# A change to a kernel

A Trainium2 kernel in Tile. Each change is traced through the code before it is run; then its result is given, and at the end why.

## The inputs

From the reference program:

~~~python
D_MODEL = 1024
BATCH = 1
SEQ = 1024
DEPTH = 1
D_MIX = D_MODEL
HGRN_WIDTH = D_MIX // 2
RET_WIDTH = D_MIX - HGRN_WIDTH
HGRN_HEADS = 4
HGRN_DK = HGRN_WIDTH // HGRN_HEADS
HGRN_DV = HGRN_WIDTH // HGRN_HEADS
RET_HEADS = 4
RET_DK = RET_WIDTH // RET_HEADS
RET_DV = RET_WIDTH // RET_HEADS
CHUNK = 64
ROPE_BASE = 10000.0
PROJ_SIZES = (HGRN_HEADS * HGRN_DK, HGRN_HEADS * HGRN_DK, HGRN_HEADS * HGRN_DV, HGRN_HEADS * HGRN_DV,
              RET_HEADS * RET_DK, RET_HEADS * RET_DK, RET_HEADS * RET_DV, RET_HEADS * RET_DV)
D_PROJ = sum(PROJ_SIZES)
N_GROUPS = 4
EXPERTS_PER_GROUP = 8
N_EXPERTS = N_GROUPS * EXPERTS_PER_GROUP
TOP_K = 2
D_EXPERT = D_MODEL // 2
MOE_BLOCK = 128
DEEPNORM_ALPHA = (2.0 * DEPTH) ** 0.25
DEEPNORM_BETA = (8.0 * DEPTH) ** -0.25
LN_EPS = 1e-5
kernel_name = "hymba_style_hgrn2_retention_hmoe_deepnorm_adaln"
~~~

The reference program's inputs, by name, type and shape:

~~~text
x: float32 [1, 1024, 1024]
c: float32 [1, 1024]
positions: int32 [1, 1024]
w_ada: float32 [1, 1024, 6144]
b_ada: float32 [1, 6144]
w_in: float32 [1, 1024, 4096]
w_out: float32 [1, 1024, 1024]
hgrn_lb: float32 [2, 512]
hgrn_norm_w: float32 [1, 512]
ret_norm_w: float32 [1, 512]
post_ln1_w: float32 [1, 1024]
post_ln1_b: float32 [1, 1024]
w_rg: float32 [1, 1024, 4]
b_rg: float32 [1, 4]
w_re: float32 [1, 1024, 32]
b_re: float32 [1, 32]
w_gate: float32 [1, 32, 1024, 512]
w_up: float32 [1, 32, 1024, 512]
w_down: float32 [1, 32, 512, 1024]
post_ln2_w: float32 [1, 1024]
post_ln2_b: float32 [1, 1024]
~~~

## The kernel

This version passes the check below. Parts that the changes do not touch are left out, as marked.

~~~python
import math
from contextlib import ExitStack
from itertools import zip_longest
import concourse.bass as bass
import concourse.tile as tile
from concourse import mybir
from concourse._compat import with_exitstack
from concourse.masks import make_identity
FT = mybir.dt.float32
FR = mybir.dt.float32r
BF = mybir.dt.bfloat16
I32 = mybir.dt.int32
AF = mybir.ActivationFunctionType
OP = mybir.AluOpType
AX = mybir.AxisListType
LNEXP = "natural_log_exp_and_others"
NSTAT = 3
# ... lines 18 to 20 left out
LOADS = ((24, 14), (10 ** 6, 11))
U0 = 9
# ... lines 23 to 30 left out
):
    nc = tc.nc
    T = x.shape[1]
    D = x.shape[2]
    NT = T // 128
    KT = D // 128
    NE = w_gate.shape[1]
    NG = 4
    EPG = NE // NG
# ... lines 40 to 44 left out
    consts = ctx.enter_context(tc.tile_pool(name="consts", bufs=1))
# ... lines 46 to 52 left out
    def pc(name="pc"):
        return psum.tile([128, 512], FT, name=name, tag="pc", bufs=4)
# ... lines 55 to 62 left out
    ident = consts.tile([128, 128], FT, name="ident")
# ... lines 64 to 67 left out
    pcol = consts.tile([128, 1], FT, name="pcol")
    nc.gpsimd.iota(pcol, pattern=[[0, 1]], base=0, channel_multiplier=1,
                   allow_small_or_imprecise_dtypes=True)
# ... lines 71 to 169 left out
    def x_norm(n):
# ... lines 171 to 173 left out
        t0, t1 = xv(n), xv(n + 1)
# ... lines 175 to 178 left out
    def split(raw, name, eng=nc.vector):
        hi, lo = stile(FR, name + "h"), stile(FR, name + "l")
        nc.scalar.activation(hi, raw, AF.Copy)
        eng.tensor_tensor(lo, raw, hi.bitcast(FT), op=OP.subtract)
        return hi, lo
# ... lines 184 to 216 left out
    def hX(half, a, kt):
        key = half, a, kt // 4
        if key not in hs_t:
# ... lines 220 to 222 left out
    with tc.tile_pool(name="pA", bufs=1) as pA:
# ... lines 224 to 311 left out
    with tc.tile_pool(name="pB", bufs=1) as pB:
        def t512(tag, bufs=1, dt=FT):
# ... lines 314 to 392 left out
        def hgrn_exp(u):
            h = u["hh"]
            s1, kp, qp = u["s1"], u["kp"], u["qp"]
# ... lines 396 to 560 left out
        def o_transposed(n, ot):
            for s in range(2):
                ps = pp()
                for j in range(4):
                    kt = 4 * s + j
                    src = ot[:, kt * 128:(kt + 1) * 128] if kt < 7 else ogl[:, n // 4, n % 4, :]
# ... lines 567 to 574 left out
        with tc.manual_schedule(engines={mybir.EngineType.Activation}):
            for n in range(17):
# ... lines 577 to 631 left out
                if n == 15:
                    oT.append(oT_tile(0))
                    ot0 = stile(FT, "ot0")[:, :D - 128]
                    nc.sync.dma_start(ot0, o_s[0][0:128, :D - 128])
                prev = u
    accx.close()
    lgp = ctx.enter_context(tc.tile_pool(name="lgp", bufs=1, reuse_waits="tile"))
    NV = NT * NE
    def rpl(name, shape, dt=FT):
        return lgp.tile(shape, dt, name=name)
    desc8 = rpl("desc8", [128, 8])
    trib = rpl("trib", [128, 128], BF)
    oneb = rpl("oneb", [128, 128], BF)
    iot = rpl("iot", [128, 128])
    iob = rpl("iob", [128, 128], BF)
    tok = rpl("tok", [128, NT, 2], BF)
    ROW = [rpl(f"row{i}", [128, NT, 128], BF) for i in range(2)]
# ... lines 649 to 651 left out
    def route_consts():
        nc.gpsimd.iota(desc8, pattern=[[-1, 8]], base=8, channel_multiplier=0, allow_small_or_imprecise_dtypes=True)
        nc.gpsimd.tensor_scalar(trib, jp, 0.0, None, op0=OP.is_gt)
        nc.gpsimd.memset(oneb, 1.0)
        nc.gpsimd.iota(iot, pattern=[[1, 128]], base=0, channel_multiplier=0, allow_small_or_imprecise_dtypes=True)
        nc.gpsimd.tensor_scalar(iob, iot, 0.0, None, op0=OP.add)
        nc.gpsimd.iota(tok[:, :, 0], pattern=[[128, NT]], base=-4096, channel_multiplier=0,
                       allow_small_or_imprecise_dtypes=True)
        nc.gpsimd.iota(tok[:, :, 1], pattern=[[0, NT]], base=0, channel_multiplier=1,
# ... lines 661 to 667 left out
    room = [(128,)] * NSTAT + [r for n, r in ROOM for _ in range(n)]
    singles = [o for o in range(NSTAT, NE) if len(room[o]) == 1]
    doubles = [o for o in range(NSTAT, NE) if len(room[o]) == 2]
    order = list(range(NSTAT)) + singles
    for j, o in enumerate(doubles):
        order.insert(NSTAT + DFIRST + DSTEP * j, o)
    xg1 = rpl("xg1", [128, D])
    eid = lgp.tile([1, NE], I32, name="eid")
    class Stream:
        def __init__(self):
            self.seq, self.at, self.raw, self.hl, self.reg = [], {}, [], [], {}
            for b in range(NE + 1):
                for m, p in ((0, b), (1, b), (2, b - 1)):
                    if 0 <= p < NE:
                        self.at[p, m] = len(self.seq)
                        self.seq += [(p, m, 0), (p, m, 1)]
        def load(self, k, dma=nc.sync):
            while len(self.raw) <= min(k, len(self.seq) - 1):
                b, m, i = self.seq[len(self.raw)]
                e = order[b]
                if e >= NSTAT:
                    if b not in self.reg:
                        self.reg[b] = nc.values_load(eid[0:1, e:e + 1], engines=[mybir.EngineType.SP],
                                                     min_val=0, max_val=NE - 1)
                    e = self.reg[b]
                raw = stile(FT, "mraw")
                dma.dma_start(raw, wstat[m][bass.ds(e, 1), :, i, :].rearrange("o p d -> (o p) d"))
                self.raw.append(raw)
        def split(self, k, eng=nc.vector):
# ... lines 697 to 710 stand in the diff
    Ms = [m.rearrange("p c g i -> p c (g i)") for m in M]
    rk = rpl("rk", [128, NT, NE])
    cnt = rpl("cnt", [128, NE])
    gparts = rpl("gparts", [128, 2, NT, 3], BF)
    def gate_parts(r, dst, src):
        nc.vector.tensor_copy(dst[0], src)
        nc.vector.tensor_sub(r, src, dst[0])
# ... lines 718 to 720 left out
    def match(Pm, io, v, c0, c1):
        for c in range(c0, c1):
            nc.vector.tensor_scalar(Pm[:, c, :], io[:, :Pm.shape[2]], v[:, c], None, op0=OP.is_equal)
# ... lines 724 to 728 left out
    def gather(gix, xg):
        nc.gpsimd.indirect_dma_start(
            out=xg, out_offset=None, in_=h_s[:, :],
            in_offset=bass.IndirectOffsetOnAxis(ap=gix, axis=0),
            bounds_check=T - 1, oob_is_err=False)
    def table(dst, fact, o0, o1):
        for i in range(2):
            for c in range(NT):
                nc.tensor.matmul(dst, ROW[i][:, c, :], fact[i][:, c, :, o0:o1],
                                 start=(i + c == 0), stop=(i == 1 and c == NT - 1))
    def rank_of(c0, c1):
        cs = slice(c0, c1)
        n = c1 - c0
        tm = [pC.tile([128, n, NE], FT, name=f"tm{i}", tag=("pm", "rem")[i], bufs=1) for i in range(2)]
        for i in range(2):
            nc.vector.tensor_mul(tm[i], Ms[i][:, cs], rk[:, cs])
        for i in range(2):
            nc.vector.tensor_reduce(rank[i][:, cs], tm[i], axis=AX.X, op=OP.add)
        for i in range(2):
            row_of(i, cs)
        for i in range(2):
            facts_of(fact_s[i][:, cs], tok[:, cs], Ms[i][:, cs, :NSTAT])
    def row_of(i, cs):
        n = cs.stop - cs.start
        nc.vector.tensor_tensor(ROW[i][:, cs], iob[:, None, :].to_broadcast([128, n, 128]),
                                rank[i][:, cs].unsqueeze(2).to_broadcast([128, n, 128]), op=OP.is_equal)
    def facts_of(dst, src, m):
# ... lines 756 to 762 stand in the diff
    def bc(ap, k):
        return ap.unsqueeze(2).to_broadcast([128, ap.shape[1], k])
    def route_choice(c0, c1):
        n = c1 - c0
        cs = slice(c0, c1)
        def first_max(src, k, name):
            m = rtile(name + "m", [n])
            nc.vector.tensor_reduce(m, src, axis=AX.X, op=OP.max)
            oh = rtile(name + "oh", [n, k])
            nc.vector.tensor_tensor(oh, src, bc(m, k), op=OP.is_equal)
            nc.vector.tensor_mul(oh, oh, desc8[:, None, 8 - k:].to_broadcast([128, n, k]))
            km = rtile(name + "k", [n])
            nc.vector.tensor_reduce(km, oh, axis=AX.X, op=OP.max)
            nc.vector.tensor_tensor(oh, oh, bc(km, k), op=OP.is_equal)
            return m, oh
        gm, ohg = first_max(gl[:, cs], NG, "g")
        em = rtile("em", [n, NG, EPG])
        nc.vector.tensor_mul(em, el[:, cs], ohg.unsqueeze(3).to_broadcast([128, n, NG, EPG]))
        es = rtile("es", [n, EPG])
        nc.vector.tensor_reduce(es, em.rearrange("p c g i -> p c i g"), axis=AX.X, op=OP.add)
        nc.vector.tensor_sub(gd[:, cs], gl[:, cs], bc(gm, NG))
        v1, oh1 = first_max(es, EPG, "a")
        nc.vector.scalar_tensor_tensor(es, oh1, -1e30, es, op0=OP.mult, op1=OP.add)
        v2, oh2 = first_max(es, EPG, "b")
        for i, oh in enumerate((oh1, oh2)):
            for g in range(NG):
# ... lines 789 to 827 stand in the diff
        if c0 == 0:
            for j in range(n):
                w = (n - j) * NE
                nc.tensor.matmul(prk[:, j * NE:n * NE], oneb if j else trib,
                                 Mb[:, :n - j].rearrange("p c e -> p (c e)"), start=(j == 0), stop=(j == n - 1),
                                 skip_group_check=True)
        else:
            for g in range(n + 1):
                pg = prk[:, g * NE:(g + 1) * NE]
                if g < n:
                    nc.tensor.matmul(pg, trib, Mb[:, c0 + g], start=True, stop=False)
                for c in range(g):
                    nc.tensor.matmul(pg, oneb, Mb[:, c0 + c], start=(g == n and c == 0), stop=False)
                nc.tensor.matmul(pg, oneb, Mbs, start=False, stop=True)
        return prk[:, :n * NE].rearrange("p (c e) -> p c e", c=n), prk[:, n * NE:(n + 1) * NE]
    def route_keep(c0, c1, prk):
        nc.vector.tensor_copy(rk[:, c0:c1], prk[0])
        if c0:
            nc.vector.tensor_copy(cnt, prk[1])
    def route_gates():
        nc.scalar.activation(gd, gd, AF.Exp)
        nc.scalar.activation(ee, ee, AF.Exp)
        pst = rtile("pst", [NT])
        nc.vector.tensor_reduce(pst, gd, axis=AX.X, op=OP.add)
        nc.vector.reciprocal(pst, pst)
        den = rtile("den", [NT])
        nc.vector.tensor_scalar(den, ee, 1.0, None, op0=OP.add)
        nc.vector.reciprocal(den, den)
        nc.vector.tensor_mul(gates[0], pst, den)
        nc.vector.tensor_mul(gates[1], gates[0], ee)
        for i in range(2):
            gate_parts(rtile("gr", [NT]), [gparts[:, i, :, k] for k in range(3)], gates[i])
    scope = ExitStack()
    with tc.tile_pool(name="pC", bufs=1, reuse_waits="tile") as pC:
        loads = {}
        def c_load(n):
            dma = nc.sync if n < 2 else nc.gpsimd
            ot = None
            if n:
                ot = pC.tile([128, D - 128], FT, name="ot", tag="ot", bufs=2)
                dma.dma_start(ot, o_s[n // 4][(n % 4) * 128:(n % 4 + 1) * 128, :D - 128])
            xt = pC.tile([128, D], FT, name="xt", tag="xt", bufs=2)
# ... lines 870 to 875 left out
        nc.sync.dma_start(rows[1], bcast_row(post_ln1_w[0], D))
        nc.sync.dma_start(rows[2], bcast_row(post_ln1_b[0], D))
        nc.sync.dma_start(rows[3], bcast_row(mod_s[2], D))
        nc.sync.dma_start(rows[0], bcast_row(mod_s[1], D))
        nc.gpsimd.memset(xg1, 0.0)
        lg = pC.tile([128, NT, 36], FT, name="lg")
        wrt = pC.tile([128, KT, 36], FT, name="wrt")
        brt = pC.tile([128, 36], FT, name="brt")
# ... lines 884 to 887 left out
        gl = lg[:, :, 0:NG]
        el = lg[:, :, NG:].rearrange("p c (g i) -> p c g i", g=NG)
        Mb = pC.tile([128, NT, NE], BF, name="Mb")
        Mbs = pC.tile([128, NE], BF, name="Mbs")
        gd = pC.tile([128, NT, NG], FT, name="gd")
        ee = pC.tile([128, NT], FT, name="ee")
        fact_s = [pC.tile([128, NT, 2, NSTAT], BF, name=f"fact_s{i}") for i in range(2)]
        hl0 = pC.tile([128, 2, NSTAT], FT, name="hl0")
        oT.append(oT_tile(1))
# ... lines 897 to 901 left out
        def c_mm(n, xt, at, fill=()):
            bb = n % 2
            t = pC.tile([128, D], FT, name="t", tag="t", bufs=2)
            py = [pp(), pp()]
            todo = [(s, kt, wa, xa) for s in range(2) for kt in range(KT) for wa, xa in PASSES]
            if n == NT - 1:
                todo.sort(key=lambda r: r[1] // 2)
            cnt_ = [0, 0]
            for s, kt, wa, xa in todo:
                sl = slice(s * 512, (s + 1) * 512)
                nc.tensor.matmul(py[s], oT[bb][:, xa, kt, :], gout[kt // 2][wa][:, kt % 2, sl],
                                 start=(cnt_[s] == 0), stop=(cnt_[s] == 3 * KT - 1))
                cnt_[s] += 1
                if cnt_[s] == 3 * KT:
                    nc.vector.scalar_tensor_tensor(t[:, sl], xt[:, sl], ALPHA, py[s], op0=OP.mult, op1=OP.add)
                now = sum(cnt_)
                if now in at:
                    at[now]()
                if fill and now >= F0 and (now - F0) % FS == 0:
                    next(fill, None)
            for _ in fill:
                pass
            return t
        def c_st1(t):
            m1 = pC.tile([128, 2], FT, name="m1", tag="m1", bufs=2)
            r1 = pC.tile([128, 1], FT, name="r1", tag="r1", bufs=2)
            ln_stats(pC, t, m1)
            rstd_of(r1, m1[:, 1:2])
            return m1, r1
        def c_ln1(t, m1, r1):
            nc.vector.scalar_tensor_tensor(t, t, m1[:, 0:1], rows[1], op0=OP.subtract, op1=OP.mult)
            nc.vector.scalar_tensor_tensor(t, t, r1, rows[2], op0=OP.mult, op1=OP.add)
        def c_st2(t):
            m2 = pC.tile([128, 2], FT, name="m2", tag="m2", bufs=2)
            r2 = pC.tile([128, 1], FT, name="r2", tag="r2", bufs=2)
            ln_stats(pC, t, m2)
            rstd_of(r2, m2[:, 1:2])
            return m2, r2
        def h_store(n):
            nc.sync.dma_start(h_s[n * 128:(n + 1) * 128, :], h2t[n])
# ... lines 942 to 948 stand in the diff
                nmr2 = pC.tile([128, 1], FT, name="nmr2", tag="nmr2", bufs=2)
                nc.vector.scalar_tensor_tensor(nmr2, m2[:, 0:1], -1.0, r2, op0=OP.mult, op1=OP.mult)
                nc.scalar.activation(h2, t, AF.Identity, bias=nmr2, scale=r2)
                nc.gpsimd.tensor_tensor(h2, h2, rows[3], op=OP.mult)
                nc.gpsimd.tensor_tensor(h2, h2, rows[0], op=OP.add)
# ... lines 954 to 956 left out
        def ax_store(n):
            nc.sync.dma_start(ax_s[n * 128:(n + 1) * 128, :], xts[n])
        def c_ax(n, t):
            nc.scalar.activation(xts[n], t, AF.Copy, scale=ALPHA)
            if n < NT - 2:
                ax_store(n)
        def c_out(t):
            hT2 = pC.tile([128, KT, 128], FT, name="hT2", tag="hT2", bufs=1)
            for s in range(2):
                ps = pc()
                for j in range(4):
                    nc.tensor.transpose(ps[:, j * 128:(j + 1) * 128], t[:, 4 * s + j::KT], ident)
                nc.scalar.activation(hT2[:, 4 * s:4 * s + 4, :].rearrange("p k t -> p (k t)"), ps, AF.Copy)
            return hT2
        def c_logits(hT2):
            pl = pc()
            for kt in range(KT):
                if kt:
                    yield
                nc.tensor.matmul(pl[:, :36], hT2[:, kt, :], wrt[:, kt, :], start=(kt == 0), stop=(kt == KT - 1))
            return pl
        def c_lg1(n, pl, m1, r1):
            lg1a(n, pl, m1)
            lg1b(n, r1)
        def lg1a(n, pl, m1):
            nc.vector.scalar_tensor_tensor(lg[:, n, :], wsum[:, 3], m1[:, 0:1], pl[:, :36], op0=OP.mult, op1=OP.subtract)
        def lg1b(n, r1):
            nc.vector.scalar_tensor_tensor(lg[:, n, :], lg[:, n, :], r1, wsum[:, 2], op0=OP.mult, op1=OP.subtract)
        def c_lg2(n, m2, r2):
            lg2a(n, m2)
            lg2b(n, r2)
        def lg2a(n, m2):
            nc.vector.scalar_tensor_tensor(lg[:, n, :], wsum[:, 1], m2[:, 0:1], lg[:, n, :], op0=OP.mult, op1=OP.add)
        def lg2b(n, r2):
            nc.vector.scalar_tensor_tensor(lg[:, n, :], lg[:, n, :], r2, brt, op0=OP.mult, op1=OP.add)
        mcol = pC.tile([128, 4, KT], FT, name="mcol")
        for i, src in enumerate((mod_s[1], mod_s[2], post_ln1_b[0], post_ln1_w[0])):
            nc.sync.dma_start(mcol[:, i, :], src.rearrange("(p k) -> p k", k=KT))
        wsh = pC.tile([128, KT, 36], FT, name="wsh", tag="pm", bufs=1)
        wred = pC.tile([128, 4, 36], FT, name="wred", tag="rem", bufs=1)
        wsum = pC.tile([128, 4, 36], FT, name="wsum")
        nc.vector.tensor_scalar(mcol[:, 1, :], mcol[:, 1, :], -1.0, None, op0=OP.mult)
        for i in range(4):
            w = wrt if i % 2 else wsh
            nc.vector.tensor_mul(w, wrt, mcol[:, i, :].unsqueeze(2).to_broadcast([128, KT, 36]))
            nc.vector.tensor_reduce(wred[:, i, :], w.rearrange("p k e -> p e k"), axis=AX.X, op=OP.add)
        def w_sums():
            ps = pc()
            nc.tensor.matmul(ps[:, :144], ones, wred.rearrange("p i e -> p (i e)"), start=True, stop=True)
# ... lines 1006 to 1012 stand in the diff
            if n < NT - 1:
                c_ln1(us[n], *s1[n])
                s2[n] = c_st2(us[n])
                c_h2(n, us[n], *s2[n])
                c_ax(n, us[n])
        def logits(n):
            pl = yield from c_logits(hT[n])
            c_lg1(n, pl, *s1[n])
            c_lg2(n, *s2[n])
        for n in range(NT - 1):
            def ahead():
                xts[n + 1] = c_in(n + 1)
                if n + 2 < NT:
                    c_load(n + 2)
            at = {3 * KT: ahead}
            if n:
                at[U0] = lambda: outer(n - 1)
            if n == 1:
                w_sums()
            t = us[n] = c_mm(n, xts[n], at, logits(n - 1) if n else ())
            s1[n] = c_st1(t)
# ... lines 1034 to 1042 stand in the diff
        a, n = NT - 2, NT - 1
        pls = {}
        def drain(g):
            while True:
                try:
                    next(g)
# ... lines 1049 to 1088 stand in the diff
        table(pi0[:, :2 * NSTAT], fact_s, 0, NSTAT)
        nc.vector.tensor_copy(hl0.rearrange("p k o -> p (k o)"), pi0[:, :2 * NSTAT])
# ... lines 1091 to 1096 stand in the diff
    nc.sync.dma_start(g2row, bcast_row(mod_s[3], D))
    rtx = ctx.enter_context(ExitStack())
    rt = rtx.enter_context(tc.tile_pool(name="rt", bufs=1, reuse_waits="tile"))
    def rtl(name, shape, dt=FT):
        return rt.tile(shape, dt, name=name)
    xgb = [xg0, xg1]
    state = {"n": 0}
    def moe_gather(gix, gt, n, do=True):
        xg = xgb[state["n"] % 2][:n]
        state["n"] += 1
# ... lines 1107 to 1109 left out
    def moe_xT(B):
        n = B["n"]
        xT = pG.tile([128, 2, KT, 128], FR, name="xT", tag="xT", bufs=2)[:, :, :, :n]
        for s in range(2):
            ps = pp()
            for j in range(4):
                nc.tensor.transpose(ps[:, j * n:(j + 1) * n], B["xg"][:, 4 * s + j::KT], ident[:n, :n])
# ... lines 1117 to 1120 left out
        B["xT"] = xT
    def moe_gu(Bs, get, between=lambda: None, last=lambda: None):
        def products(m, B):
            ps = pp()[:B["n"]]
            n = 0
            for kt in range(KT):
                if kt % 4 == 0:
                    gv = [t.rearrange("p (k f) -> p k f", k=4) for t in get(m, kt // 4, False)]
                for wa, xa in PASSES:
                    nc.tensor.matmul(ps, B["xT"][:, xa, kt, :], gv[wa][:, kt % 4, :],
                                     start=(n == 0), stop=(n == 3 * KT - 1))
                    n += 1
                if kt == 3 and B is Bs[-1]:
                    get(m, 0, True)
            if m == 0:
                B["ac"] = pG.tile([128, 512], FT, name="ac", tag="ac", bufs=2)[:B["n"]]
                nc.scalar.activation(B["ac"], ps, AF.Silu)
            else:
                if B is Bs[-1]:
                    last()
                nc.vector.tensor_mul(B["ac"], B["ac"], ps)
        for B in Bs:
            products(0, B)
            if B is Bs[0]:
                between()
            if B is Bs[-1]:
                get(0, 1, True)
            products(1, B)
    def moe_aT(B):
# ... lines 1150 to 1156 stand in the diff
        B["aT"] = aTt
# ... lines 1158 to 1164 stand in the diff
                gv = [t.rearrange("p (k f) -> p k f", k=2) for t in get(2, i, False)]
                for s in range(2):
                    for ft in range(2):
                        for wa, xa in PASSES:
                            nc.tensor.matmul(py[s], aTt[:, xa, 2 * i + ft, :], gv[wa][:, ft, s * 512:(s + 1) * 512],
                                             start=(n[s] == 0), stop=(n[s] == 11))
                            n[s] += 1
                if i == 0 and B is Bs[-1]:
# ... lines 1173 to 1178 stand in the diff
            nc.gpsimd.indirect_dma_start(
                out=ax_s[:, :], out_offset=bass.IndirectOffsetOnAxis(ap=B["gix"][:, :1], axis=0),
                in_=y, in_offset=None, bounds_check=T - 1, oob_is_err=False, compute_op=OP.add)
            if B is Bs[-1]:
                get(2, 1, True)
    def slot_info(Pms, infos):
        pi = pc()
        for k, (Pm, inf) in enumerate(zip(Pms, infos)):
            slots(pi[:Pm.shape[2], :5], Pm, inf, k * NT, len(Pms) * NT)
        return pi
    flat = [(b, q) for b in range(NE) for q in range(len(room[order[b]]))]
    blocks = {}
    TWO = sorted(doubles)
    assert TWO == list(range(NSTAT, NSTAT + len(TWO))) and len(TWO) <= 3
    def fetch(t, do=True):
        if t >= len(flat):
            return
        b, q = flat[t]
        o = order[b]
        n = room[o][q]
        col = NE + TWO.index(o) if q else o
        blocks[b, q] = moe_gather(gixs[:n, col:col + 1], gats[:n, col:col + 1], n, do)
    def tiles_of(b):
        return [blocks[b, q] for q in range(len(room[order[b]]))]
# ... lines 1203 to 1228 stand in the diff
    NTW = len(TWO)
    def facts(pi, c0, o0, o1):
        w = o1 - o0
        v = [pi[:, k * w:(k + 1) * w] for k in range(5)]
        sc = rtl(f"sc{c0}", [128, 3, w])
        nc.vector.tensor_copy(sc[:, :2], pi[:, :2 * w].rearrange("p (k o) -> p k o", k=2))
        nc.vector.tensor_copy(sc[:, 2], v[2])
# ... lines 1236 to 1245 stand in the diff
            nc.vector.tensor_reduce(place[i], tmp[i], axis=AX.X, op=OP.add)
# ... lines 1247 to 1269 stand in the diff
    ost = rpl("ost", [128, NE])
    nov_i = rpl("nov_i", [128, 1], I32)
    jt = rpl("jt", [128, 1])
    def rest():
        size = [sum(r) for r in room]
        nc.vector.memset(cov, float(size[-1]))
        for o in range(NE - 1, 0, -1):
            if size[o] != size[o - 1]:
                nc.vector.tensor_scalar(nb, og_, float(o), float(size[o - 1] - size[o]), op0=OP.is_lt, op1=OP.mult)
                nc.vector.tensor_add(cov, cov, nb)
        nc.vector.tensor_sub(cnt, cnt, cov)
        nc.vector.tensor_scalar(nb, cnt, 0.0, None, op0=OP.is_gt)
        for q in range(1, NT - 1):
            nc.vector.scalar_tensor_tensor(nb, cnt, 128.0 * q, nb, op0=OP.is_gt, op1=OP.add)
        nc.vector.tensor_tensor_scan(oend, ones[:, :NE], nb, 0.0, op0=OP.mult, op1=OP.add)
        nc.vector.tensor_sub(ost, oend, nb)
        nc.vector.scalar_tensor_tensor(ost, ost, 128.0, cov, op0=OP.mult, op1=OP.subtract)
        nc.vector.tensor_copy(nov_i, oend[:, NE - 1:NE])
        nc.vector.memset(jt, 0.0)
    getw = [(lambda m, i, done, b=b: (stream.done if done else stream.use)(b, m, i)) for b in range(NE)]
    at = {f: t for t, f in enumerate(flat)}
    for b in range(NE):
# ... lines 1292 to 1317 stand in the diff
    lPm = [t.rearrange("p (c t) -> p c t", c=NT) for t in stile(BF, "lPm").rearrange("p (i d) -> i p d", i=2)]
    lr_ = [stile(FT, f"lraw{i}") for i in range(4)]
    axt = [stile(FT, f"axt{i}").rearrange("p (n d) -> p n d", n=2) for i in range(NT // 2)]
    for n in range(2):
        nc.sync.dma_start(lw[:, n, :], bcast_row((post_ln2_w, post_ln2_b)[n][0], D))
    nov = nc.values_load(nov_i[0:1, 0:1], min_val=0, max_val=40)
    with tc.For_i(0, nov, 1):
        codes, infov = [], []
        for i in range(2):
            tv = lr_[i][:, :NV].rearrange("p (c e) -> p c e", c=NT)
            r = pM.tile([128, NT], FT, name="lr", tag="lr", bufs=1)
            cd = pM.tile([128, NT], FT, name=f"cd{i}", tag=f"cd{i}", bufs=1)
            for dst, row, op in ((r, cov, OP.subtract), (cd, ost, OP.add)):
                nc.vector.tensor_tensor(tv, rk, row[:, None, :].to_broadcast([128, NT, NE]), op=op)
                nc.vector.tensor_mul(tv, tv, Ms[i])
                nc.vector.tensor_reduce(dst, tv, axis=AX.X, op=OP.add)
# ... lines 1334 to 1336 left out
            codes.append(cd.unsqueeze(2))
            iv = pM.tile([128, NT, 5], BF, name=f"iv{i}", tag=f"iv{i}", bufs=1)
            for k in range(2):
                nc.vector.tensor_copy(iv[:, :, k], tok[:, :, k])
            gate_parts(pM.tile([128, NT], FT, name="lgr", tag="lgr", bufs=1),
                       [iv[:, :, 2 + k] for k in range(3)], gates[i])
            infov.append(iv)
        le = causal[:, :NE]
        ej = pM.tile([128, 1], FT, name="ej", tag="ej", bufs=1)
        wix = pM.tile([128, 2], I32, name="wix", tag="wix", bufs=1)
        ioj = jp
        nc.vector.tensor_scalar(le, oend, jt, None, op0=OP.is_le)
        nc.vector.tensor_reduce(ej, le, axis=AX.X, op=OP.add)
        nc.vector.tensor_scalar(ej, ej, float(NE - 1), 128.0, op0=OP.min, op1=OP.mult)
        nc.vector.tensor_scalar(ej, ej, pcol, 2.0, op0=OP.add, op1=OP.mult)
        for i in range(2):
            nc.vector.tensor_scalar(wix[:, i:i + 1], ej, float(i), None, op0=OP.add)
        nc.vector.tensor_scalar(le[:, 0:1], jt, 128.0, None, op0=OP.mult)
        nc.vector.tensor_scalar(ioj, iot, le[:, 0:1], None, op0=OP.add)
# ... lines 1356 to 1359 left out
        sc = pM.tile([128, 8], FT, name="sc", tag="sc", bufs=1)
        gix = pM.tile([128, 1], I32, name="gix", tag="gix", bufs=1)
        gt = pM.tile([128, 1], FT, name="gt", tag="gt", bufs=1)
# ... lines 1363 to 1366 left out
        B = moe_gather(gix, gt, 128)
        def get(m, i, done):
# ... lines 1369 to 1372 left out
                nc.gpsimd.indirect_dma_start(
                    out=raw[:], out_offset=None, in_=wviews[m],
                    in_offset=bass.IndirectOffsetOnAxis(ap=wix[:, i:i + 1], axis=0))
                hi, lo = gl[2 * (k % 4)], gl[2 * (k % 4) + 1]
# ... lines 1377 to 1385 left out
    with tc.manual_schedule(engines={E.Activation, E.DVE, E.Pool, E.PE}):
# ... lines 1387 to 1390 left out
        def ln_a(n):
            t = axt[n // 2][:, n % 2, :]
            m1 = pM.tile([128, 2], FT, name="m1", tag="m1", bufs=4)
            r1 = pM.tile([128, 2], FT, name="r1", tag="r1", bufs=4)
# ... lines 1395 to 1437 left out
def kernel(**inputs):
# ... lines 1439 to 1445 left out
    for name in _INS:
        a = _np.ascontiguousarray(inputs[name])
        arrays[f"in_{name}_dram"] = a
        args.append(nc.dram_tensor(f"in_{name}_dram", a.shape, _mybir.dt.from_np(a.dtype), kind="ExternalInput").ap())
    args.append(nc.dram_tensor("out_0_dram", inputs["x"].shape, _mybir.dt.float32, kind="ExternalOutput").ap())
# ... lines 1451 to 1454 left out
~~~

## The check

Each version is built for the chip and then run in the instruction-level simulator with its race detector on. The run must end, and the outputs must be finite and agree with the reference within bounds. A version can fail by a data race, a semaphore race, a deadlock, NaN or inf, wrong values, a read of memory that it has not written, or a refusal by the build. The simulator fills memory that was never written with NaN and refuses most reads of bytes that still belong to an earlier tile. Tile gives a tile its slot at its first write; tiles of one tag take their slots in the order in which the code first writes them, while other ready work may be reordered; a deadlock over slots is found when the kernel is built.

## Change 1, to the kernel above

~~~diff
--- before.py
+++ after.py
@@ -697,14 +697,14 @@
             while len(self.hl) <= min(k, len(self.seq) - 1):
                 self.load(len(self.hl))
                 k1 = len(self.hl)
-                pool = self.seq[k1][1:] == (0, 0) or k1 == 6
+                pool = self.seq[k1][1:] == (0, 0) and self.seq[k1][0] > 1
                 self.hl.append(split(self.raw[k1], "gm", nc.gpsimd if pool else eng))
         def use(self, b, m, i):
             return self.hl[self.at[b, m] + i]
         def done(self, b, m, i):
             k = self.at[b, m] + i
             self.split(k + 1 + AHEAD)
-            self.load(k + next(a for last, a in LOADS if k < last))
+            self.load(min(k + next(a for last, a in LOADS if k < last), 15 if k < 3 else len(self.seq)))
     stream = Stream()
     gates = [rpl("gate1", [128, NT]), rpl("gate2", [128, NT])]
     M = [rpl(f"M{i}", [128, NT, NG, EPG]) for i in range(2)]
@@ -756,7 +756,7 @@
         shape = list(dst.shape)
         nc.vector.tensor_tensor(dst, m[:, :, None, :].to_broadcast(shape), src.unsqueeze(3).to_broadcast(shape),
                                 op=OP.mult)
-    NR = NT - 2
+    NR = NT - 3
     F0, FS = 25, 1
     def rtile(name, shape):
         return pC.tile([128] + shape, FT, name="r" + name, tag="r" + name, bufs=1)
@@ -789,39 +789,6 @@
                 nc.vector.tensor_mul(M[i][:, cs, g, :], oh, bc(ohg[:, :, g], EPG))
         nc.vector.tensor_add(Mb[:, cs], Ms[0][:, cs], Ms[1][:, cs])
         nc.vector.tensor_sub(ee[:, cs], v2, v1)
-    def choose(c):
-        def t1(name, shape):
-            return pC.tile([128] + shape, FT, name=f"r{name}{c}", tag=f"o{name}{c}", bufs=1)
-        def first_max(src, k, name):
-            m, km, oh = t1(name + "m", [1]), t1(name + "k", [1]), t1(name + "oh", [k])
-            nc.vector.tensor_reduce(m, src, axis=AX.X, op=OP.max)
-            yield
-            nc.vector.scalar_tensor_tensor(oh, src, m, desc8[:, 8 - k:], op0=OP.is_equal, op1=OP.mult)
-            yield
-            nc.vector.tensor_reduce(km, oh, axis=AX.X, op=OP.max)
-            yield
-            nc.vector.tensor_scalar(oh, oh, km, None, op0=OP.is_equal)
-            yield
-            return m, oh
-        gm, ohg = yield from first_max(gl[:, c], NG, "g")
-        em, es = t1("em", [NG, EPG]), t1("es", [EPG])
-        ob = ohg.unsqueeze(2).to_broadcast([128, NG, EPG])
-        nc.vector.tensor_mul(em, el[:, c], ob)
-        yield
-        nc.vector.tensor_reduce(es, em.rearrange("p g i -> p i g"), axis=AX.X, op=OP.add)
-        yield
-        v = []
-        for i in range(2):
-            m, oh = yield from first_max(es, EPG, "ab"[i])
-            if i == 0:
-                nc.vector.scalar_tensor_tensor(es, oh, -1e30, es, op0=OP.mult, op1=OP.add)
-            nc.vector.tensor_mul(M[i][:, c], oh[:, None, :].to_broadcast([128, NG, EPG]), ob)
-            yield
-            v.append(m)
-        nc.vector.tensor_add(Mb[:, c], Ms[0][:, c], Ms[1][:, c])
-        yield
-        nc.vector.tensor_scalar(gd[:, c], gl[:, c], gm, None, op0=OP.subtract)
-        nc.vector.tensor_sub(ee[:, c:c + 1], v[1], v[0])
     def route_rank(c0, c1):
         n = c1 - c0
         prk = pc()
@@ -942,7 +909,7 @@
         h2t = {}
         def c_h2(n, t, m2, r2):
             h2 = pC.tile([128, D], FT, name="h2", tag="h2", bufs=2)
-            if n < NT - 2:
+            if n > NT - 3:
                 nc.vector.scalar_tensor_tensor(h2, t, m2[:, 0:1], rows[3], op0=OP.subtract, op1=OP.mult)
                 nc.vector.scalar_tensor_tensor(h2, h2, r2, rows[0], op0=OP.mult, op1=OP.add)
             else:
@@ -1006,7 +973,7 @@
             nc.vector.tensor_copy(wsum.rearrange("p i e -> p (i e)"), ps[:, :144])
             nc.vector.tensor_add(brt, brt, wsum[:, 0])
         xts, h2s = {0: c_in(0)}, {}
-        stream.load(3)
+        stream.load(2)
         us, s1, s2, hT = {}, {}, {}, {}
         def outer(n):
             hT[n] = c_out(us[n])
@@ -1034,9 +1001,14 @@
             if n == 1:
                 route_consts()
             if n == 2:
-                stream.split(0, nc.gpsimd)
+                stream.split(0)
             if n == 3:
-                stream.load(4)
+                route_choice(0, 3)
+            if n == 4:
+                stream.split(1)
+                stream.load(3)
+            if n == 5:
+                route_choice(3, 5)
         stream.load(5)
         E = mybir.EngineType
         scope.enter_context(tc.manual_schedule(engines={E.Activation, E.DVE, E.Pool, E.PE, E.SP}))
@@ -1049,40 +1021,35 @@
                 except StopIteration as done:
                     return done.value
         stream.load(7)
-        us[n] = c_mm(n, xts[n], {U0: lambda: (outer(a), route_choice(0, NR))})
-        stream.split(2, nc.gpsimd)
-        stream.load(8)
+        prk0 = []
+        def ranks0():
+            outer(a)
+            prk0.append(route_rank(0, NR))
+            route_keep(0, NR, prk0[0])
+            rank_of(0, NR)
+        us[n] = c_mm(n, xts[n], {U0: ranks0}, logits(a))
         ax_store(a)
         h_store(a)
         stream.load(12)
-        pls[a] = drain(c_logits(hT[a]))
-        s1[n] = c_st1(us[n])
-        lg1a(a, pls[a], s1[a][0])
-        outer(n)
-        prk0 = route_rank(0, NR)
-        pls[n] = drain(c_logits(hT[n]))
-        t, (m1, r1) = us[n], s1[n]
+        t = us[n]
+        m1, r1 = s1[n] = c_st1(t)
+        hT[n] = c_out(t)
+        pl = drain(c_logits(hT[n]))
         nc.vector.scalar_tensor_tensor(t, t, m1[:, 0:1], rows[1], op0=OP.subtract, op1=OP.mult)
-        lg1b(a, s1[a][1])
         nc.vector.scalar_tensor_tensor(t, t, r1, rows[2], op0=OP.mult, op1=OP.add)
-        lg2a(a, s2[a][0])
         s2[n] = c_st2(t)
-        lg2b(a, s2[a][1])
+        lg1a(n, pl, m1)
+        lg1b(n, r1)
+        lg2a(n, s2[n][0])
+        lg2b(n, s2[n][1])
+        route_choice(NR, NT)
         with nc.allow_low_precision("counts of at most 8"):
             nc.vector.tensor_reduce(Mbs, Mb[:, :NR].rearrange("p c e -> p e c"), axis=AX.X, op=OP.add)
-        lg1a(n, pls[n], m1)
-        lg1b(n, r1)
-        lg2a(n, s2[n][0])
         c_h2(n, t, *s2[n])
-        lg2b(n, s2[n][1])
         c_ax(n, t)
         h_store(n)
         ax_store(n)
-        for _ in zip_longest(choose(a), choose(n)):
-            pass
-        route_keep(0, NR, prk0)
         prk1 = route_rank(NR, NT)
-        rank_of(0, NR)
         route_keep(NR, NT, prk1)
         rank_of(NR, NT)
         pi0 = pc()
@@ -1091,6 +1058,7 @@
         tokens_at(gixs[:, :NSTAT], hl0[:, 0], hl0[:, 1])
         gather(gixs[:, 0:1], xg0)
         gather(gixs[:, 1:2], xg1)
+        stream.split(2)
         route_gates()
     pG = ctx.enter_context(tc.tile_pool(name="pG", bufs=1, reuse_waits="tile"))
     g2row = pG.tile([128, D], FT, name="g2row", tag="g2row", bufs=1)
@@ -1150,7 +1118,7 @@
         ps, n = pc(), B["n"]
         for ft in range(4):
             nc.tensor.transpose(ps[:, ft * n:(ft + 1) * n], B["ac"][:, ft::4], ident[:n, :n])
-        aTt = pM.tile([128, 2, 4, 128], FR, name="aTt", tag="aTt", bufs=2)[:, :, :, :n]
+        aTt = pG.tile([128, 2, 4, 128], FR, name="aTt", tag="aTt", bufs=2)[:, :, :, :n]
         pv = ps[:, :4 * n].rearrange("p (k t) -> p k t", k=4)
         nc.scalar.activation(aTt[:, 0], pv, AF.Copy)
         nc.vector.tensor_sub(aTt[:, 1], pv, aTt[:, 0].bitcast(FT))
@@ -1158,7 +1126,6 @@
     def moe_down(Bs, get, ahead=lambda: None):
         for B in Bs:
             aTt = B["aT"]
-            y = pM.tile([128, D], FT, name="y", tag="y", bufs=2)[:B["n"]]
             py = [pc()[:B["n"]] for _ in range(2)]
             n = [0, 0]
             for i in range(2):
@@ -1173,6 +1140,7 @@
                     get(2, 0, True)
             if B is Bs[-1]:
                 ahead()
+            y = state["pM"].tile([128, D], FT, name="y", tag="y", bufs=2)[:B["n"]]
             for s in range(2):
                 sl = slice(s * 512, (s + 1) * 512)
                 nc.vector.scalar_tensor_tensor(y[:, sl], py[s], B["gt"], g2row[:B["n"], sl], op0=OP.mult, op1=OP.mult)
@@ -1203,26 +1171,33 @@
     def xT_of(t):
         if t < len(flat):
             moe_xT(blocks[flat[t]])
-            fetch(t + 2)
+            if t != 1:
+                fetch(t + 2)
     fetch(0, False)
     fetch(1, False)
-    stream.split(3, nc.gpsimd)
-    stream.load(13, nc.gpsimd)
-    key = rtl("key", [128, NE])
-    nc.vector.scalar_tensor_tensor(key, cnt, float(NE), iot[:, :NE], op0=OP.mult, op1=OP.subtract)
-    nc.vector.memset(key[:, :NSTAT], -float(NE))
-    more = rtl("more", [128, NE, NE], BF)
-    nc.vector.tensor_tensor(more, key[:, None, :].to_broadcast([128, NE, NE]),
-                            key.unsqueeze(2).to_broadcast([128, NE, NE]), op=OP.is_gt)
+    xT_of(0)
+    stream.split(3)
+    stream.load(13)
     og_ = rpl("og_", [128, NE])
-    nc.vector.tensor_reduce(og_, more, axis=AX.X, op=OP.add)
-    nc.vector.tensor_scalar(og_, og_, float(NSTAT), None, op0=OP.add)
-    nc.vector.tensor_copy(og_[:, :NSTAT], iot[:, :NSTAT])
-    os_ = rtl("os_", [128, NE])
-    nc.vector.tensor_mul(os_[:NE], og_[:NE], ident[:NE, :NE])
-    oc = rtl("oc", [128, 1])
-    nc.vector.tensor_reduce(oc[:NE], os_[:NE], axis=AX.X, op=OP.add)
-    nc.vector.tensor_scalar(os_[:NE], iot[:NE, :NE], oc[:NE], None, op0=OP.is_equal)
+    def places():
+        key = rtl("key", [128, NE])
+        nc.vector.scalar_tensor_tensor(key, cnt, float(NE), iot[:, :NE], op0=OP.mult, op1=OP.subtract)
+        nc.vector.memset(key[:, :NSTAT], -float(NE))
+        more = rtl("more", [128, NE, NE], BF)
+        nc.vector.tensor_tensor(more, key[:, None, :].to_broadcast([128, NE, NE]),
+                                key.unsqueeze(2).to_broadcast([128, NE, NE]), op=OP.is_gt)
+        nc.vector.tensor_reduce(og_, more, axis=AX.X, op=OP.add)
+    def order_of():
+        nc.vector.tensor_scalar(og_, og_, float(NSTAT), None, op0=OP.add)
+        nc.vector.tensor_copy(og_[:, :NSTAT], iot[:, :NSTAT])
+        os_ = rtl("os_", [128, NE])
+        nc.vector.tensor_mul(os_[:NE], og_[:NE], ident[:NE, :NE])
+        oc = rtl("oc", [128, 1])
+        nc.vector.tensor_reduce(oc[:NE], os_[:NE], axis=AX.X, op=OP.add)
+        nc.vector.tensor_scalar(os_[:NE], iot[:NE, :NE], oc[:NE], None, op0=OP.is_equal)
+        pe_ = pc()
+        nc.tensor.matmul(pe_[0:1, :NE], pcol[:NE], os_[:NE], start=True, stop=True)
+        nc.vector.tensor_copy(eid, pe_[0:1, :NE])
     place = [rtl(f"place{i}", [128, NT]) for i in range(2)]
     tmp = [rtl(f"tmp{i}", [128, NT, NE]) for i in range(2)]
     fact = [rtl(f"fact{i}", [128, NT, 5, NE], BF) for i in range(2)]
@@ -1236,10 +1211,7 @@
         tokens_at(gixs[:, c0:c0 + w], sc[:, 0], sc[:, 1])
         nc.vector.tensor_add(sc[:, 2], sc[:, 2], v[3])
         nc.vector.tensor_add(gats[:, c0:c0 + w], sc[:, 2], v[4])
-    def all_order():
-        pe_ = pc()
-        nc.tensor.matmul(pe_[0:1, :NE], pcol[:NE], os_[:NE], start=True, stop=True)
-        nc.vector.tensor_copy(eid, pe_[0:1, :NE])
+    def all_facts():
         for i in range(2):
             nc.vector.tensor_mul(tmp[i], Ms[i], og_[:, None, :].to_broadcast([128, NT, NE]))
         for i in range(2):
@@ -1247,23 +1219,22 @@
         for i in range(2):
             nc.vector.tensor_tensor(tmp[i], iot[:, None, :NE].to_broadcast([128, NT, NE]),
                                     place[i].unsqueeze(2).to_broadcast([128, NT, NE]), op=OP.is_equal)
+        for i in range(2):
+            facts_of(fact[i][:, :, 0:2], tok, tmp[i])
+        for i in range(2):
+            facts_of(fact[i][:, :, 2:5], gparts[:, i], tmp[i])
     def all_slots():
-        for i in range(2):
-            facts_of(fact[i][:, :, 0:2], tok, tmp[i])
-        for i in range(2):
-            facts_of(fact[i][:, :, 2:5], gparts[:, i], tmp[i])
         pi = pc()
         table(pi[:, :5 * NE], fact, 0, NE)
         facts(pi, 0, 0, NE)
-    def more_slots():
+    def more_rows():
         for i in range(2):
             nc.vector.tensor_scalar(rank[i], rank[i], -128.0, None, op0=OP.add)
             row_of(i, slice(0, NT))
+    def more_slots():
         pi = pc()
         table(pi[:, :5 * NTW], fact, NSTAT, NSTAT + NTW)
         facts(pi, NE, 0, NTW)
-    xT_of(0)
-    all_order()
     cov = rpl("cov", [128, NE])
     nb = rpl("nb", [128, NE])
     oend = rpl("oend", [128, NE])
@@ -1292,26 +1263,39 @@
         for B in tiles_of(b - 1) if b > 1 else []:
             moe_aT(B)
         def between():
-            if b == 0:
-                all_slots()
-            elif b == 1:
+            if b == 1:
                 moe_aT(blocks[0, 0])
+                all_facts()
             if (b, 1) in at:
                 xT_of(at[b, 1])
-        moe_gu(tiles_of(b), getw[b], between, more_slots if b == 0 else lambda: None)
+        def last():
+            if b == 0:
+                places()
+            elif b == 1:
+                all_slots()
+                fetch(3)
+        def ahead():
+            if b == 1:
+                more_slots()
+                rtx.close()
+                state["pM"] = ctx.enter_context(tc.tile_pool(name="pM", bufs=1, reuse_waits="tile"))
+            elif b == NE - 1:
+                moe_aT(blocks[b, 0])
+        moe_gu(tiles_of(b), getw[b], between, last)
         if b < NE - 1:
             xT_of(at[b + 1, 0])
         if b == 0:
-            rtx.close()
-            pM = ctx.enter_context(tc.tile_pool(name="pM", bufs=1, reuse_waits="tile"))
+            order_of()
             getw[0](1, 1, True)
         else:
+            if b == 1:
+                more_rows()
             if b == NE - 6:
                 rest()
             getw[b](1, 1, True)
-            moe_down(tiles_of(b - 1), getw[b - 1],
-                     (lambda: moe_aT(blocks[b, 0])) if b == NE - 1 else lambda: None)
+            moe_down(tiles_of(b - 1), getw[b - 1], ahead)
     moe_down(tiles_of(NE - 1), getw[NE - 1])
+    pM = state["pM"]
     scope.close()
     lw = stile(FT, "lw").rearrange("p (n d) -> p n d", n=2)
     gl = [stile(FR, f"gl{i}") for i in range(8)]
~~~

### Trace

**1. The diff, in order.**
- `Stream.split`: different Pool/DVE choice. `done`: load index capped at 15 while k < 3.
- `NR` becomes 5. `choose` goes, with its `o…` tags.
- `c_h2`: the DVE and ACT/Pool branches swap tiles.
- Prologue: `load(2)`, `split(0)`, `route_choice(0,3)`, `split(1)`, `load(3)`, `route_choice(3,5)`.
- Last tile: `ranks0` inside `c_mm`, `logits(a)` as fill, `route_choice(5,8)`, then `split(2)` after the gathers.
- `aTt` moves from pM to pG. `y` comes from `state["pM"]` after `ahead()`.
- `xT_of(1)` no longer fetches tile 3. `places`, `order_of`, `all_facts`, `all_slots`, `more_rows` and `more_slots` are spread over b = 0 and 1. pM opens inside `ahead` at b = 1.

**2. Is `eid` read before it is written?** The sequence numbers are b=0: k 0–3. Then (1,0) is 4,5; (1,1) is 6,7; (0,2) is 8,9; (2,0) is 10,11; (2,1) is 12,13; (1,2) is 14,15; and (3,0) is 16,17. `order[0..2]` are below NSTAT, so `values_load(eid…)` first happens at k = 16. Before `order_of`, the calls are `done` for k = 0, 1, 2. Their targets are min(14,15), min(15,15) and min(16,15), so 14, 15, 15. `getw[0](1,1,True)` (k = 3, target 17) follows `order_of()`, which copies `eid`. The split inside `done` reaches at most 3+AHEAD. AHEAD is in omitted lines; only a value of 13 or more would break the cap. The cap closes the question on the printed numbers.

**3. Are logits ready for each `route_choice`?** `c_mm(n)` carries `logits(n-1)`, so after n = 3, lg 0..2 exist, and after n = 5, lg 0..4 exist. `desc8` is written at n = 1. `logits(5)` runs at n = 6 and `logits(6)` in the last `c_mm`. That generator first runs at `now` = 25, while `ranks0` at 9 has set `hT[6]` and `s2[6]` through `outer(a)` (6 < 7). Row 7 is done with `drain`, `lg1a`, `lg1b`, `lg2a`, `lg2b` before `route_choice(5,8)`. `wsum` and `brt` come from `w_sums` at n = 1. All eight rows are covered.

**4. Ranks.** `route_rank(0,5)` has j = 0 writing columns 0:160 with `start`, then j = 1..4 adding on 32:160 down to 128:160. Each column is set before it is added to. In `route_rank(5,8)`, groups g = 0,1,2 each start and stop before the next start clears the bank's bits. Group g = 3 starts at c = 0 and adds `Mb[:,5..7]` and `Mbs`. The Trainium skill's PSUM page warns that a second `first_mm` breaks a group still open in the bank; none is open here. `Mbs` sums `Mb[:, :5]`, keeps its low-precision scope, and precedes the matmul. `cnt` is written in the second `route_keep`. `rank_of` covers 0:5 and 5:8, both before `table(pi0…)`.

**5. PSUM slots in the last tile.** `c_out` takes two `pc`, `prk` a third, `pl` a fourth. Each has its ACT or DVE reader traced before the slot is next needed. DVE order puts `route_keep` and `rank_of` ahead of the `py` evacuation, and neither waits for `c_mm`'s later matmuls. No cycle.

**6. `c_h2` swapped.** Tiles 0–5 use ACT, then two Pool ops, all in SBUF; 6 and 7 use DVE. Both compute (t−m2)·r2·rows[3]+rows[0]. Could Pool's `c_load(n+2)`, waiting for an `xt` slot, block h2? The release of `xts[n]` needs ACT's `c_ax(n)`. ACT's h2 write before it needs the h2 slot of n−2, whose Pool ops are traced before that load. No loop arises.

**7. Does the shared slot order deadlock?** The `stile` slot count is not printed. If everything shares one tag, the stream at `load(7)` holds raws 2–7 plus four halves: 10, against 9 before. A wait there would be for `gout`, freed by `c_mm(7)`. Nothing that `c_mm(7)` needs stands behind `load(7)` on SP: the stores of h2 4 and 5 were traced earlier. At `load(12)` it is 11+4 = 15 against 16 before. `split(2)` peaks at 17, and `split(3)` at 10+6+2 = 18, which equals the old peak. `load(13)` on SP has only more loads behind it.

**8. The gathers.** `xT_of(0)` reads xg0, then `fetch(2)` refills it with column 2, written by `tokens_at(gixs[:, :NSTAT]…)`. `xT_of(1)` comes in b = 0, after its `moe_gu`. At b = 1 `last()` runs `all_slots()` and then `fetch(3)`, refilling buffer 1 after its read. `xT_of(2)` then calls `fetch(4)`. Buffer parity 0,1,0,1,0 holds.

**9. Does `fetch(4)` read an unwritten column?** `more_slots` writes `gixs[:, 32:]` only in the `ahead` of b = 1, after `fetch(4)`. If `flat[4]` were (3,1), column 32 would be read too early. That holds only if DFIRST = 0. With DFIRST ≥ 1, `flat[4]` is (4,0) and the earliest overflow tile is `flat[5]`, fetched from `xT_of(3)` in b = 2. DFIRST is in omitted lines, so this remains open without a printed fault.

**10. Facts and gates.** `places` (b = 0 `last`) reads unmodified `cnt` and writes `og_`. `order_of` finishes `og_`. `all_facts` at b = 1 reads it. `all_slots` writes `gats` 0..31 before `moe_down(tiles_of(0))` first reads `B["gt"]`. `more_rows` rewrites ROW after the first `table`, and `more_slots` follows. `rest` changes `cnt` only at b = 26.

**11. Pools.** `tiles_of(0)` has one block, so `ahead()` sets `state["pM"]` before `y`. `rtx.close()` comes after the last rt use. PSUM there is `py` ×2 plus `pi`: three of four. `pM = state["pM"]` serves the loop code. For space, rt is 128+2048+128+4+64+2048+5120+384+36 = 9960 bytes, now beside `aTt`'s 8192: 18152. Old pM had 16384 plus small tiles. The growth is under 2 KiB in a phase where the pC work tiles (t, xt, h2 at 8192 each, ot 7168, hT2 4096) are gone. The total cannot be formed, but pG's g2row, xT, ac and aTt (4096+16384+4096+8192) plus rt make about 42 KiB, comparable with pC's visible tiles.

**12. Weighing.** No printed line yields a certain fault. The riskiest new access is `fetch(4)` before `more_slots`, harmless when DFIRST ≥ 1. Next is the `eid` read, closed by the cap of 15. The forecast is a pass, with an unwritten index read as the residual risk.

Verdict before the run: it passes the check (chance of passing: 80 in 100).

### Result

The version passed the check. It also gave the right result on a Trainium2 chip.

## Why change 1 passed

A near version read memory that it had not written, or went out of bounds:

~~~text
RuntimeError: Attempt to read data for sbuf tensor eid_4628 (id: 484) accessed memory that's potentially conflicting with
  - g1row_4058 (line 619, id: 421)
~~~

From that version to this one:

~~~diff
--- before.py
+++ after.py
@@ -705,5 +705,5 @@
             k = self.at[b, m] + i
             self.split(k + 1 + AHEAD)
-            self.load(k + next(a for last, a in LOADS if k < last))
+            self.load(min(k + next(a for last, a in LOADS if k < last), 15 if k < 3 else len(self.seq)))
     stream = Stream()
     gates = [rpl("gate1", [128, NT]), rpl("gate2", [128, NT])]
~~~

The easiest place to break was the register read of `eid`. The change drops the `all_order()` call before the expert loop. `eid` is now written by `nc.vector.tensor_copy(eid, pe_[0:1, :NE])` inside `order_of()`, which is traced only after `moe_gu` of b = 0.

During that `moe_gu`, `done` runs for k = 0, 1 and 2. With `LOADS` adding 14, the uncapped targets are 14, 15 and 16. Entry 16 is (3, 0, 0), the first with `order[b] >= NSTAT`, so `load` would call `nc.values_load(eid[0:1, e:e + 1], ...)` ahead of the write. The cap `15 if k < 3` stops at entry 15, (1, 2, 1). The call for k = 3, target 17, comes after `order_of()`.

The near version lacks only that cap, and its message names the pair: a read of `eid` meets bytes last held by `g1row`. `eid` had not yet been written.

The deciding rule comes from the code and the message. Dependencies follow trace order, so a read traced before the first write has no producer to wait for, and the simulator refuses bytes of an earlier tile. In the kernel before the change `all_order()` stood ahead of the loop, so the same target 16 was harmless.

The trace in hindsight. Step 2 decided it; its targets 14, 15, 15, first `eid` load at 16 and AHEAD bound of 13 recount correctly. One side remark is false: step 7's "only more loads behind it". SP also gets `values_load` of `eid`, which waits for the DVE copy; with target 17 it is traced after `order_of()`, so no harm follows.

Step 12 ranked `fetch(4)` as riskiest, while the near run shows the `eid` read. Step 9's count is right, and the pass settles its doubt: no unwritten column was read. Steps 2 and 9 rested on the left-out AHEAD and DFIRST, step 7 on the left-out `stile` slot count, and step 11 on a space total that could not be formed. The pass settles these for this build. The chip run is a separate result.

To carry over. When a table's write is moved later past prefetch calls, compute each call's highest prefetch index and check that none reaches the first entry that reads the table before the write is traced.
